# A change to a kernel

A Trainium2 kernel in raw Bass for eight cores. Each change is traced through the code before it is run; then its result is given, and at the end why.

## The inputs

From the reference program:

~~~python
D_MODEL = 1024
BATCH = 4
SEQ = 4096
DEPTH = 2
GRID_W = 64
CTX_LEN = 256
POOL_WIDTH = 512
POOL_GROUPS = 4
POOL_GROUP_DIM = POOL_WIDTH // POOL_GROUPS
POOL_WINDOWS = (2, 4, 8, 16)
N_HEADS = 8
N_KV_HEADS = 2
HEAD_DIM = 64
Q_GROUP = N_HEADS // N_KV_HEADS
ATTN_WIDTH = N_HEADS * HEAD_DIM
KV_WIDTH = N_KV_HEADS * HEAD_DIM
MIX_WIDTH = POOL_WIDTH + ATTN_WIDTH
PROJ_WIDTH = POOL_WIDTH + ATTN_WIDTH + 2 * KV_WIDTH
WINDOW = 128
BLOCK = 128
ROPE_BASE = 10000.0
ROPE_AXIS_DIM = HEAD_DIM // 2
D_FF = 2816
N_MOD = 9
EPS = 1e-6
NEG_INF = -1e30
def setup_inputs(seed: int = 0) -> dict:
    key = jax.random.key(seed)
    ks = jax.random.split(key, 24)
    f32 = jnp.float32
    nrm = lambda k, shape, s: jax.random.normal(k, shape, f32) * s
    gain = lambda k, shape: 1.0 + 0.1 * jax.random.normal(k, shape, f32)
    return {
        "x": nrm(ks[0], (BATCH, SEQ, D_MODEL), 1.0),
        "c": nrm(ks[1], (BATCH, D_MODEL), 1.0),
        "ctx": nrm(ks[2], (BATCH, CTX_LEN, D_MODEL), 1.0),
        "c_ctx": nrm(ks[3], (D_MODEL,), 1.0),
        "w_mod": nrm(ks[4], (DEPTH, D_MODEL, N_MOD * D_MODEL), D_MODEL ** -0.5),
        "b_mod": nrm(ks[5], (DEPTH, N_MOD * D_MODEL), 0.02),
        "norm_ffn1": gain(ks[6], (DEPTH, D_MODEL)),
        "w_ffn1_in": nrm(ks[7], (DEPTH, D_MODEL, 2 * D_FF), D_MODEL ** -0.5),
        "w_ffn1_out": nrm(ks[8], (DEPTH, D_FF, D_MODEL), D_FF ** -0.5),
        "norm_mix": gain(ks[9], (DEPTH, D_MODEL)),
        "w_in": nrm(ks[10], (DEPTH, D_MODEL, PROJ_WIDTH), D_MODEL ** -0.5),
        "w_pool": nrm(ks[11], (DEPTH, POOL_GROUPS, POOL_GROUP_DIM, POOL_GROUP_DIM), POOL_GROUP_DIM ** -0.5),
        "pool_scale": gain(ks[12], (DEPTH, POOL_WIDTH)),
        "sink": nrm(ks[13], (DEPTH, N_HEADS), 1.0),
        "w_out": nrm(ks[14], (DEPTH, MIX_WIDTH, D_MODEL), MIX_WIDTH ** -0.5),
        "norm_ffn2": gain(ks[15], (DEPTH, D_MODEL)),
        "w_ffn2_in": nrm(ks[16], (DEPTH, D_MODEL, 2 * D_FF), D_MODEL ** -0.5),
        "w_ffn2_out": nrm(ks[17], (DEPTH, D_FF, D_MODEL), D_FF ** -0.5),
        "norm_final": gain(ks[18], (D_MODEL,)),
    }
~~~

## The kernel

This version passes the check below. Parts that the changes do not touch are left out, as marked.

~~~python
import numpy as np
from contextlib import ExitStack
import concourse.bass as bass
import concourse.mybir as mybir
from concourse.bass_utils import run_bass_kernel_spmd
F32 = mybir.dt.float32
BF16 = mybir.dt.bfloat16
AF = mybir.ActivationFunctionType
ALU = mybir.AluOpType
D = 1024
DFF = 2816
NJ = DFF // 128
# ... lines 13 to 15 left out
NCOL = 2560
# ... lines 17 to 19 left out
DEPTH = 2
# ... lines 21 to 27 left out
class Arena:
# ... lines 29 to 31 left out
    def view(self, off, dtype, shape):
        esz = 4 if dtype == F32 else 2
        n = int(np.prod(shape))
        assert off % 4 == 0 and off + n * esz <= self.nbytes, (off, n, esz, self.nbytes)
        ap = self.t[:, off // 4: off // 4 + (n * esz + 3) // 4]
        if dtype != F32:
            ap = ap.bitcast(dtype)
        if len(shape) == 2:
            ap = ap.rearrange("p (a b) -> p a b", a=shape[0])
        elif len(shape) == 3:
            ap = ap.rearrange("p (a b c) -> p a b c", a=shape[0], b=shape[1])
        return ap
def subtiles(n, step=512):
    out, off = [], 0
    while off < n:
        m = min(step, n - off)
        out.append((off, m))
        off += m
    return out
class Step:
    def __init__(self, kind):
        self.kind = kind
class Signal:
    def __init__(self, handle):
        self.sem, self.count = handle, 0
    def tick(self, by=1):
        self.count += by
        return self.sem, self.count
    def now(self):
        return (self.sem, self.count) if self.count else None
# ... lines 62 to 64 left out
    def lacks(self, ev):
        if ev is None or self.least.get(ev[0].name, 0) >= ev[1]:
            return False
        self.least[ev[0].name] = ev[1]
        return True
def build():
    nc = bass.Bass("TRN2", target_bir_lowering=False)
    es = ExitStack()
    with es:
        def din(name, shape):
            return nc.dram_tensor(name, list(shape), F32, kind="ExternalInput").ap()
        xT = din("xT", [128, 8, NCOL])
        cT = din("cT", [128, 8, 2])
        wmod = din("wmod", [DEPTH, 72, 128, 8 * 128])
# ... lines 79 to 82 left out
        wo = din("wo", [DEPTH, 2, 8, 128, NJ * 128])
# ... lines 84 to 93 left out
        A = Arena(nc, es, 212480, "arena")
# ... lines 95 to 103 left out
        hT = alloc(F32, [8, NCOL], dma=True)
        cTs = alloc(F32, [8, 2])
        bm_l = [alloc(F32, [72]) for _ in range(2)]
        gn_l = [alloc(F32, [3, 8]) for _ in range(2)]
# ... lines 108 to 110 left out
        sc = alloc(BF16, [8, 2])
        modraw_l = [alloc(F32, [72, 2]) for _ in range(2)]
        Amod_l = [alloc(F32, [3, 8, 2]) for _ in range(2)]
# ... lines 114 to 119 left out
        rstd = alloc(F32, [512])
        pos[0] = (pos[0] + 511) // 512 * 512
        PH2 = pos[0]
        nTb = alloc(BF16, [8, 1280], dma=True)
        gTb = alloc(BF16, [NJ, 1280], dma=True)
        NAB, NWO, NWM = 3, 2, 3
        wo_s = [alloc(BF16, [NJ, 128], dma=True) for i in range(NWO)]
        wab_s = [alloc(BF16, [2, 8, 128], dma=True) for i in range(NAB)]
# ... lines 128 to 133 stand in the diff
        cst = [alloc(F32, [2, 256]) for _ in range(2)]
        rt = [alloc(F32, [256]) for _ in range(2)]
        band = alloc(BF16, [4, 552])
        assert pos[0] <= PH2 + 20480
        pos[0] = PH2 + 20480
        wou = alloc(BF16, [8, D])
# ... lines 140 to 160 left out
        assert pos[0] <= A.nbytes, pos[0]
        ps = [es.enter_context(nc.psum_tensor("ps%d" % i, [128, 512], F32)) for i in range(8)]
        PA, PB, PY, PSS, PM = (0, 1), (2, 3), (4, 5), 6, 7
        SBANKS, PVBANKS, FILL = (0, 1, 2), (3, 4), (5, 6, 7)
        signals = {}
        def signal(name):
# ... lines 167 to 173 stand in the diff
        out_sent = [signal("out_sent%d" % k) for k in range(8)]
        vec_in, c_in, sinkf_in, consts_set, silu_c = [signal(s) for s in ("vec_in", "c_in", "sinkf_in", "consts_set", "silu_c")]
        mod_mm, mod_added, mod_set = signal("mod_mm"), signal("mod_added"), signal("mod_set")
        squared, sq_added, summed, logged, rstd_set = [signal(s) for s in ("squared", "sq_added", "summed", "logged", "rstd_set")]
        times, normed = signal("times"), signal("normed")
        a_full, b_full, silu_done, gated = signal("a_full"), signal("b_full"), signal("silu_done"), signal("gated")
        out_full, resid_added = signal("out_full"), signal("resid_added")
        gain_times, fin_dve, fin_pool = signal("gain_times"), signal("fin_dve"), signal("fin_pool")
# ... lines 182 to 191 left out
        plan = []
        def step(kind):
            st = Step(kind)
            plan.append(st)
            return st
        turn = {}
        def next_of(name, n):
            turn[name] = turn.get(name, -1) + 1
            return turn[name] % n
        emptied = [None] * 8
        h_final = {}
        def h_when(k, c0, n):
# ... lines 204 to 210 stand in the diff
        def deal(main, side):
            side = list(side)
            total, done = len(side), 0
            for i, f in enumerate(main):
                f()
                while done < total and done * len(main) < (i + 1) * total:
                    side[done]()
                    done += 1
            run(side[done:])
        def nothing():
            pass
# ... lines 222 to 229 stand in the diff
                out.append(lambda m=m: mod_finish(l, m))
            return out
# ... lines 232 to 242 stand in the diff
            emptied[PM] = mod_added_at[l, m] = mod_added.tick(2)
            if m % 3 == 2:
# ... lines 245 to 250 stand in the diff
            st.added = mod_added_at[l, 3 * i + 1]
            st.one_added = mod_set.tick(2)
            scaled_ready[l, i] = mod_set.tick(2)
        def mod_gate(l, i):
            st = step("mod_gate")
# ... lines 256 to 261 left out
        def square_step(k, c0, n, where=0):
# ... lines 263 to 276 left out
        def rms_step(n, added, bank, where=0):
# ... lines 278 to 284 left out
        def norm_tile(l, i, c0, n, dst, bank):
            tile = {}
            def square(k):
                tile["added"] = square_step(k, c0, n)
            def rms():
                tile["rstd"] = rms_step(n, tile["added"], bank())
# ... lines 291 to 297 stand in the diff
                st.dst, st.dst_free = dst, nT_free.get(dst[0], ())
                tmp_free[st.slot] = normed_at[dst] = normed.tick()
            tile["square"] = [lambda k=k: square(k) for k in range(8)]
            tile["rms"] = rms
            tile["scale"] = [lambda k=k, a=a, m=m, s=s: scale(k, a, m, s)
                             for k in range(8) for (a, m, s) in colset_ranges(c0, n)]
            return tile
        normed_at = {}
        def chain(tiles):
            out = []
            for t in range(len(tiles) + 1):
                sq = list(tiles[t]["square"]) if t < len(tiles) else [nothing, nothing]
                out += sq[:2]
                rest = sq[2:]
                if t:
                    out.append(tiles[t - 1]["rms"])
                    for f in tiles[t - 1]["scale"]:
                        out.append(f)
                        if rest:
                            out.append(rest.pop(0))
                out += rest
            return out
# ... lines 320 to 326 left out
        ab_free, wo_free, sa_free = [None] * NAB, [None] * NWO, [None] * 2
        g_at, g_free = {}, {}
        def seg_tiles(l, i, c0, sn):
            return [norm_tile(l, i, c0 + off, n, ("nT", off), lambda: PSS) for (off, n) in subtiles(sn)]
        slot_of = {}
        def load_ab_of(l, f, si, j):
            ld = step("load_ab")
            ld.l, ld.f, ld.j = l, f, j
# ... lines 335 to 341 stand in the diff
            def one_slot():
                count["slot"] += 1
                while count["done"] < len(extra) and count["done"] * slots < count["slot"] * len(extra):
                    extra[count["done"]]()
                    count["done"] += 1
            for si, (c0, sn) in enumerate(segs):
# ... lines 348 to 355 stand in the diff
                    st.slot, st.loaded = slot_of[l, f, si, j]
                    st.ready = normed_at["nT", off]
                    st.p = next_of("p", 2)
                    st.a_free, st.b_free = emptied[PA[st.p]], emptied[PB[st.p]]
                    st.a_full, st.b_full = a_full.tick(), b_full.tick()
                    st.sa_free, st.g_free = sa_free[st.p], g_free.get(off)
                    emptied[PA[st.p]] = st.silu = silu_done.tick()
# ... lines 363 to 378 stand in the diff
                            side[emitted]()
                            emitted += 1
                run(side[emitted:])
                if lastseg:
# ... lines 383 to 409 stand in the diff
            resid(st, c0 + off, n)
            if on_out[0]:
                on_out[0](d, c0 + off, n)
        cs_free, cs_at, fill_turn = [None, None], {}, [0]
        utok_free, utok_at, k_at, v_at, q_at = [None] * 6, {}, {}, {}, {}
# ... lines 415 to 421 left out
        def mix_norm(l, h):
            c0, n = half_cols(h, l)
            return norm_tile(l, 1, c0, n, ("nTt%d" % (h % 2), 0), fill_bank)
# ... lines 425 to 592 left out
        def weave(units, fill, side, side_from=0.0):
            total = sum(c for c, _ in fill) or 1.0
            done, fi, si = 0.0, 0, 0
            n = max(len(units), 1)
            for ui in range(n):
                if units:
                    unit(*units[ui])
                while fi < len(fill) and done + 0.5 * fill[fi][0] <= total * (ui + 1) / n:
                    done += fill[fi][0]
                    fill[fi][1]()
                    fi += 1
                    share = (done / total - side_from) / (1.0 - side_from)
                    while not units and si < len(side) and si < share * len(side):
                        side[si]()
                        si += 1
                share = ((ui + 1) / n - side_from) / (1.0 - side_from)
                while units and si < len(side) and si < share * len(side):
                    side[si]()
                    si += 1
            for c, f in fill[fi:]:
                f()
            run(side[si:])
        def mix(l, nxt):
            last = l == DEPTH - 1
            first = 1 if last else 0
# ... lines 618 to 623 left out
            def kv(h):
                return [(0.96, lambda: proj_v(l, h))] + [(0.88, lambda g=g: proj_k(l, h, g)) for g in range(2)]
            def us(h):
                return [(1.72, lambda tb=tb: proj_u(l, h, tb)) for tb in range(1 if last and h == 9 else 2)]
            def qs(h):
                return [(0.88, lambda c=c: proj_q(l, h, c)) for c in range(4)]
            def pools(h):
                return [(0.5, lambda p=p: pool(l, h, p, 1 if h == 9 else 2)) for p in range(2)]
            def outs(h, half):
                n = 128 if h == 9 else 256
                return [(0.0, lambda: settle(half))] + [(0.88 if n == 256 else 0.5, lambda d=d: mix_out(l, h, d, n, half)) for d in range(8)]
            fuses = [(0.43, lambda g=g: fuse(l, g)) for g in range(4)]
            scales = [(0.0, pool_weights)]
            nT_free["nT"] = None
# ... lines 638 to 657 stand in the diff
                else:
# ... lines 659 to 666 stand in the diff
                    load_cs(l, h + 2)
                    side = chain([mix_norm(l, h + 2)])
                weave(units, fill, side, side_from)
            run([f for _, f in outs(end, halves[end])])
            wo_free[:] = [out_full.now()] * NWO
        def mix_leave(l):
# ... lines 673 to 680 stand in the diff
                tile["added"] = square_step(k, c0, n)
                gain(k)
            def gain(k):
                st = step("gain")
                st.k, st.c0, st.n = k, c0, n
                st.squared = squared.now()
                tile["gain", k] = gain_times.tick()
            def rms():
                tile["rstd"] = rms_step(n, tile["added"], PSS)
            def scale(k, eng="dve"):
                st = step("final")
                st.k, st.c0, st.n, st.rstd, st.gain, st.eng, st.where = k, c0, n, tile["rstd"], tile["gain", k], eng, 0
# ... lines 693 to 696 left out
            tile["square"] = [lambda k=k: square(k) for k in range(8)]
            tile["rms"] = rms
            tile["scale"] = [lambda k=k: scale(k) for k in range(8)]
            return tile
        def final_last(tiles):
# ... lines 702 to 708 left out
            def finish():
                for w, (c0, n) in enumerate(tiles):
                    state["rstd", w] = rms_step(n, state["added", w], (PSS, PM)[w], w)
                for w, (c0, n) in enumerate(tiles):
                    for k in range(8):
                        st = step("final")
                        st.k, st.c0, st.n, st.rstd, st.gain, st.where = k, c0, n, state["rstd", w], state["gain", w, k], w
                        st.eng = "pool" if k % 3 == 2 else "dve"
# ... lines 717 to 746 stand in the diff
        def watch():
            on_out[0] = on_row
        def fin_first():
            return chain([final_tile(256, 512), final_tile(768, 512)])
        ffn(1, 1, 2, [(256, 1024), (1280, 1024)], in_extra=fin_first() + [watch])
        finish()
        def tensor_program(e):
# ... lines 754 to 756 left out
            for st in plan:
                if st.kind == "mod_chunk":
                    if st.c == 0:
                        if waited.lacks(st.bank_free):
                            e.wait_ge(*st.bank_free)
                    if waited.lacks(st.loaded):
                        e.wait_ge(*st.loaded)
# ... lines 764 to 769 stand in the diff
                        e.wait_ge(*st.bank_free)
                    if waited.lacks(st.added):
                        e.wait_ge(*st.added)
                    e.matmul(ps[st.bank][:, 0:st.n], ones, (sumb, sumb2)[st.where][:, 0:st.n],
                             start=True, stop=True).then_inc(summed.sem, 1)
                elif st.kind == "ffn_in":
                    if waited.lacks(st.loaded):
                        e.wait_ge(*st.loaded)
# ... lines 778 to 781 left out
                    for k in range(8):
                        mm = e.matmul(ps[PA[st.p]][:, 0:st.n], wab_s[st.slot][:, 0, k, :],
                                      nTb[:, k, st.off:st.off + st.n], start=(k == 0), stop=(k == 7))
                    mm.then_inc(a_full.sem, 1)
                    if waited.lacks(st.b_free):
                        e.wait_ge(*st.b_free)
                    for k in range(8):
                        mm = e.matmul(ps[PB[st.p]][:, 0:st.n], wab_s[st.slot][:, 1, k, :],
                                      nTb[:, k, st.off:st.off + st.n], start=(k == 0), stop=(k == 7))
                    mm.then_inc(b_full.sem, 1)
                elif st.kind == "ffn_out":
                    if waited.lacks(st.loaded):
                        e.wait_ge(*st.loaded)
                    if waited.lacks(st.g):
                        e.wait_ge(*st.g)
                    if waited.lacks(st.bank_free):
                        e.wait_ge(*st.bank_free)
                    for j in range(NJ):
                        mm = e.matmul(ps[st.bank][:, 0:st.n], wo_s[st.slot][:, j, :],
                                      gTb[:, j, st.off:st.off + st.n], start=(j == 0), stop=(j == NJ - 1))
                    mm.then_inc(out_full.sem, 1)
                elif st.kind == "proj_v":
# ... lines 804 to 807 left out
                    if waited.lacks(st.bank_free):
                        e.wait_ge(*st.bank_free)
                    for tb in range(st.nb):
                        for k in range(8):
                            mm = e.matmul(ps[st.bank][:, tb * 128:(tb + 1) * 128], nTt[st.b][:, k, tb * 128:(tb + 1) * 128],
                                          w_in[:, k, 512:640], start=(k == 0), stop=(k == 7))
                    mm.then_inc(v_full.sem, 1)
                elif st.kind == "proj_k":
                    if waited.lacks(st.bank_free):
                        e.wait_ge(*st.bank_free)
                    for k in range(8):
                        mm = e.matmul(ps[st.bank][:, 0:st.n], w_in[:, k, 640 + 128 * st.g:768 + 128 * st.g],
                                      nTt[st.b][:, k, 0:st.n], start=(k == 0), stop=(k == 7))
                    mm.then_inc(k_full.sem, 1)
                elif st.kind == "proj_u":
                    if waited.lacks(st.bank_free):
                        e.wait_ge(*st.bank_free)
                    for k in range(8):
                        mm = e.matmul(ps[st.bank][:, :], nTt[st.b][:, k, st.tb * 128:(st.tb + 1) * 128],
                                      w_in[:, k, 0:512], start=(k == 0), stop=(k == 7))
                    mm.then_inc(u_full.sem, 1)
                elif st.kind == "proj_q":
                    if waited.lacks(st.bank_free):
                        e.wait_ge(*st.bank_free)
                    for k in range(8):
                        mm = e.matmul(ps[st.bank][:, 0:st.n], w_in[:, k, 896 + 128 * st.c:1024 + 128 * st.c],
                                      nTt[st.b][:, k, 0:st.n], start=(k == 0), stop=(k == 7))
                    mm.then_inc(q_full.sem, 1)
                elif st.kind == "pool":
# ... lines 837 to 842 left out
                    for gi in range(2):
                        g = 2 * st.p + gi
                        for si, (blk, table, t0, o, m) in enumerate(st.srcs):
                            m = min(m, st.n - o)
                            mm = e.matmul(ps[st.bank][:, 256 * gi + o:256 * gi + o + m],
# ... lines 848 to 888 left out
                elif st.kind == "mix_out":
# ... lines 890 to 899 left out
                    for c in range(8):
                        mm = e.matmul(ps[st.bank][:, 0:st.n], wou[:, c, st.d * 128:(st.d + 1) * 128],
                                      mixcat[st.b][:, c, 0:st.n], start=(c == 0), stop=(c == 7))
                    mm.then_inc(out_full.sem, 1)
        def scalar_program(e):
# ... lines 905 to 908 left out
            for st in plan:
# ... lines 910 to 917 left out
                elif st.kind == "rms":
# ... lines 919 to 921 left out
                    op = e.activation(r, ps[st.bank][:, 0:st.n], AF.Ln, bias=epsb[:, 0:1],
                                      scale=1.0 / D).then_inc(logged.sem, 1)
                    if waited.lacks(st.summed):
                        op._wait_ge(*st.summed)
                    op = e.activation(r, r, AF.Exp, scale=-0.5).then_inc(rstd_set.sem, 1)
                    if waited.lacks(st.logged):
                        op._wait_ge(*st.logged)
                elif st.kind == "scale":
                    if waited.lacks(st.mod):
                        e.wait_ge(*st.mod)
# ... lines 932 to 934 left out
                    to, off = {"nT": nTb, "nTt0": nTt[0], "nTt1": nTt[1]}[st.dst[0]], st.dst[1]
                    op = e.activation(to[:, st.k, off + st.off:off + st.off + st.n], tmp_s[st.slot][:, 0:st.n], AF.Identity,
                                      bias=modraw_l[st.l][:, 24 * st.i + st.k, st.s:st.s + 1],
                                      scale=Amod_l[st.l][:, st.i, st.k, st.s:st.s + 1]).then_inc(normed.sem, 1)
                    if waited.lacks(st.times):
                        op._wait_ge(*st.times)
                elif st.kind == "ffn_in":
                    if waited.lacks(st.sa_free):
                        e.wait_ge(*st.sa_free)
                    op = e.activation(sa_s[st.p][:, 0:st.n], ps[PA[st.p]][:, 0:st.n], AF.Silu).then_inc(silu_done.sem, 1)
# ... lines 945 to 953 left out
                elif st.kind == "proj_v":
# ... lines 955 to 959 left out
                    if waited.lacks(st.full):
                        op._wait_ge(*st.full)
                elif st.kind == "score":
                    if waited.lacks(st.pt_free):
                        e.wait_ge(*st.pt_free)
                    op = e.activation(PT[st.pt], ps[st.bank][:, :], AF.Exp, scale=0.125).then_inc(exped.sem, 1)
                    if waited.lacks(st.full):
                        op._wait_ge(*st.full)
                elif st.kind == "attend":
# ... lines 969 to 971 left out
                    op = e.activation(rcp[rows, :], ps[st.bank][rows, :], AF.Ln).then_inc(pv_logged.sem, 1)
                    if waited.lacks(st.full):
                        op._wait_ge(*st.full)
                    op = e.activation(rcp[rows, :], rcp[rows, :], AF.Exp, scale=-1.0).then_inc(recip_set.sem, 1)
                    if waited.lacks(st.logged):
                        op._wait_ge(*st.logged)
                elif st.kind == "gain":
                    if waited.lacks(st.squared):
                        e.wait_ge(*st.squared)
                    e.activation(hT[:, st.k, st.c0:st.c0 + st.n], hT[:, st.k, st.c0:st.c0 + st.n], AF.Identity,
                                 scale=gf[:, st.k:st.k + 1]).then_inc(gain_times.sem, 1)
        def vector_program(e):
# ... lines 984 to 987 left out
            for st in plan:
                if st.kind == "mod_finish":
                    if waited.lacks(st.full):
                        e.wait_ge(*st.full)
                    pmv = ps[PM][:, 16 * st.m:16 * st.m + 16].rearrange("p (m t) -> p m t", t=2)
# ... lines 993 to 998 stand in the diff
                        e.wait_ge(*st.added)
                    for t in range(2):
                        e.tensor_scalar(Amod[:, i, :, t], modraw[:, (3 * i + 1) * 8:(3 * i + 2) * 8, t], 1.0, None,
                                        ALU.add).then_inc(mod_set.sem, 1)
                    if waited.lacks(st.one_added):
                        e.wait_ge(*st.one_added)
                    for t in range(2):
                        e.tensor_tensor(Amod[:, i, :, t], Amod[:, i, :, t], gn_l[st.l][:, i, :],
                                        ALU.mult).then_inc(mod_set.sem, 1)
                elif st.kind == "mod_gate":
                    if waited.lacks(st.added):
                        e.wait_ge(*st.added)
                    e.tensor_scalar(gate_l[st.l][:, st.i], modraw_l[st.l][:, (3 * st.i + 2) * 8:(3 * st.i + 3) * 8, :],
                                    0.5 if st.i != 1 else 1.0, None, ALU.mult).then_inc(mod_set.sem, 1)
                elif st.kind == "scale":
                    if waited.lacks(st.rstd):
                        e.wait_ge(*st.rstd)
                    op = e.tensor_tensor(tmp_s[st.slot][:, 0:st.n], hT[:, st.k, st.a:st.a + st.n],
                                         rstd[:, st.off:st.off + st.n], ALU.mult).then_inc(times.sem, 1)
                    if waited.lacks(st.slot_free):
                        op._wait_ge(*st.slot_free)
                elif st.kind == "ffn_in":
                    if waited.lacks(st.b_full):
                        e.wait_ge(*st.b_full)
                    if waited.lacks(st.g_free):
                        e.wait_ge(*st.g_free)
                    op = e.tensor_tensor(gTb[:, st.j, st.off:st.off + st.n], sa_s[st.p][:, 0:st.n], ps[PB[st.p]][:, 0:st.n],
                                         ALU.mult).then_inc(gated.sem, 1)
                    if waited.lacks(st.silu):
                        op._wait_ge(*st.silu)
                elif st.kind in ("ffn_out", "mix_out"):
                    if waited.lacks(st.gate):
                        e.wait_ge(*st.gate)
                    if waited.lacks(st.full):
                        e.wait_ge(*st.full)
                    for (a, m, s) in st.parts:
                        o = a - st.c0
                        e.scalar_tensor_tensor(hT[:, st.d, a:a + m], ps[st.bank][:, o:o + m],
                                               gate_l[st.l][:, st.i, st.d, s:s + 1], hT[:, st.d, a:a + m],
                                               ALU.mult, ALU.add).then_inc(resid_added.sem, 1)
# ... lines 1039 to 1042 left out
                elif st.kind == "pool_weights":
# ... lines 1044 to 1047 left out
                    for g in range(4):
                        e.tensor_scalar(wplTs_h[st.loads.tb][:, g, :], wplT_h[st.loads.tb][:, g, :],
                                        psc_h[st.loads.tb][:, g:g + 1], None, ALU.mult).then_inc(wpl_scaled.sem, 1)
                elif st.kind == "fuse":
                    if waited.lacks(st.full):
                        e.wait_ge(*st.full)
                    for hf in range(2):
                        e.tensor_copy(wou[:, st.g, hf * 512:(hf + 1) * 512], ps[st.banks[hf]][:, :]).then_inc(fused.sem, 1)
                elif st.kind == "proj_k":
# ... lines 1057 to 1061 left out
                    op = e.tensor_tensor(rt[0][:, 0:n], ps[st.bank][:, 0:n], cs[:, 0, 0:n], ALU.mult).then_inc(roped.sem, 1)
                    if waited.lacks(st.full):
                        op._wait_ge(*st.full)
                    for (to, fr) in ((0, 64), (64, 0)):
                        e.tensor_tensor(rt[1][to:to + 64, 0:n], ps[st.bank][fr:fr + 64, 0:n], cs[to:to + 64, 1, 0:n],
                                        ALU.mult).then_inc(roped.sem, 1)
                    op = e.tensor_tensor(kT[:, st.g, st.c0:st.c0 + n], rt[0][:, 0:n], rt[1][:, 0:n],
                                         ALU.add).then_inc(k_set.sem, 1)
                    if waited.lacks(st.roped):
                        op._wait_ge(*st.roped)
                elif st.kind == "proj_u":
                    if waited.lacks(st.utok_free):
                        e.wait_ge(*st.utok_free)
                    op = e.tensor_copy(utok[st.blk % 6], ps[st.bank][:, :]).then_inc(u_set.sem, 1)
                    if waited.lacks(st.full):
                        op._wait_ge(*st.full)
                elif st.kind == "proj_q":
# ... lines 1079 to 1083 left out
                    if waited.lacks(st.full):
                        e.wait_ge(*st.full)
                    for hh in range(2):
                        q = ps[st.bank][64 * hh:64 * hh + 64, 0:n]
                        for part in range(2):
                            rows = slice(64 * part, 64 * part + 64)
                            e.tensor_tensor(qT[st.b][rows, 2 * st.c + hh, 0:n], q, cs[rows, part, 0:n],
                                            ALU.mult).then_inc(q_set.sem, 1)
                elif st.kind == "pool":
# ... lines 1093 to 1097 left out
                    if waited.lacks(st.full):
                        op._wait_ge(*st.full)
                elif st.kind == "cover":
# ... lines 1101 to 1103 left out
                    op = e.tensor_tensor(p, p, mask_s[:, st.mask, :].unsqueeze(1).broadcast_to([128, 4, 128]),
                                         ALU.mult).then_inc(masked.sem, 1)
                    if waited.lacks(st.exped):
                        op._wait_ge(*st.exped)
                elif st.kind == "attend":
                    rows, den = slice(64 * st.g, 64 * st.g + 64), slice(64 - 64 * st.g, 128 - 64 * st.g)
                    if waited.lacks(st.full):
                        e.wait_ge(*st.full)
                    if waited.lacks(st.out_free):
                        e.wait_ge(*st.out_free)
                    op = e.tensor_tensor(mixcat[st.b][rows, 4:8, st.qc:st.qc + 128],
                                         ps[st.bank][rows, :].rearrange("p (h q) -> p h q", h=4),
                                         rcp[den, :].rearrange("p (h q) -> p h q", h=4), ALU.mult).then_inc(att_set.sem, 1)
                    if waited.lacks(st.recip):
                        op._wait_ge(*st.recip)
                elif st.kind == "final" and st.eng == "dve":
                    r = (rstd, tmp_s[0])[st.where]
                    if waited.lacks(st.rstd):
                        e.wait_ge(*st.rstd)
                    if waited.lacks(st.gain):
                        e.wait_ge(*st.gain)
                    e.tensor_tensor(hT[:, st.k, st.c0:st.c0 + st.n], hT[:, st.k, st.c0:st.c0 + st.n], r[:, 0:st.n],
                                    ALU.mult).then_inc(fin_dve.sem, 1)
# ... lines 1127 to 1133 stand in the diff
                                ).then_inc(wm_in[st.slot].sem, 16)
                elif st.kind == "load_ab":
                    if waited.lacks(st.slot_free):
                        e.wait_ge(*st.slot_free)
                    e.dma_start(out=wab_s[st.slot], in_=wab[st.l, st.f, st.j].rearrange("p (a k c) -> p a k c", a=2, k=8)
                                ).then_inc(wab_in[st.slot].sem, 16)
                elif st.kind == "load_wo":
                    if waited.lacks(st.slot_free):
                        e.wait_ge(*st.slot_free)
                    e.dma_start(out=wo_s[st.slot], in_=wo[st.l, st.f, st.d].rearrange("p (j c) -> p j c", j=NJ)
                                ).then_inc(wo_in[st.slot].sem, 16)
                elif st.kind == "square" and st.k > 0:
# ... lines 1146 to 1151 left out
                    op = e.tensor_tensor(to[:, 0:st.n], total[:, 0:st.n], sqf[st.slot][:, 0:st.n],
                                         ALU.add).then_inc(sq_added.sem, 1)
# ... lines 1154 to 1171 left out
                elif st.kind == "final" and st.eng == "pool":
                    r = (rstd, tmp_s[0])[st.where]
                    if waited.lacks(st.rstd):
                        e.wait_ge(*st.rstd)
                    if waited.lacks(st.gain):
                        e.wait_ge(*st.gain)
                    e.tensor_tensor(hT[:, st.k, st.c0:st.c0 + st.n], hT[:, st.k, st.c0:st.c0 + st.n], r[:, 0:st.n],
                                    ALU.mult).then_inc(fin_pool.sem, 1)
        def sync_program(e):
            waited = Waited()
            e.dma_start(out=cTs, in_=cT).then_inc(c_in.sem, 16)
            for st in plan:
                if st.kind == "opening":
                    for k in range(8):
                        e.dma_start(out=hT[:, k, 0:512], in_=xT[:, k, 0:512]).then_inc(x_in[k].sem, 16)
                    for l in range(2):
                        e.dma_start(out=bm_l[l], in_=bmod[l]).then_inc(vec_in.sem, 16)
                        e.dma_start(out=gn_l[l], in_=gains[l]).then_inc(vec_in.sem, 16)
                        e.dma_start(out=sinkf_l[l][0:1, :], in_=sinkrow[l]).then_inc(sinkf_in.sem, 16)
                    e.dma_start(out=gf, in_=gfin).then_inc(vec_in.sem, 16)
# ... lines 1192 to 1199 stand in the diff
                    e.dma_start(out=wplT_h[st.tb], in_=wpoolT[st.l]).then_inc(wpl_in.sem, 16)
                    e.dma_start(out=psc_h[st.tb], in_=pscale[st.l]).then_inc(psc_in.sem, 16)
                elif st.kind == "load_cs":
                    if waited.lacks(st.cs_free):
                        e.wait_ge(*st.cs_free)
                    e.dma_start(out=cst[st.b][:, :, 0:st.n], in_=csT[:, :, st.c0:st.c0 + st.n]).then_inc(cs_in[st.b].sem, 16)
# ... lines 1206 to 1210 left out
            for k in range(8):
                e.wait_ge(*out_sent[k].now())
# ... lines 1213 to 1224 left out
def prep_shared(inp):
# ... lines 1226 to 1232 left out
    wab, wo = [], []
# ... lines 1234 to 1314 left out
    for core in range(8):
# ... lines 1316 to 1320 left out
    for core in range(8):
# ... lines 1322 to 1326 left out
~~~

## The check

Each version is built for the chip and then run in the instruction-level simulator with its race detector on. The run must end, and the outputs must be finite and agree with the reference within bounds. A version can fail by a data race, a semaphore race, a deadlock, NaN or inf, wrong values, a read of memory that it has not written, or a refusal by the build. The simulator fills memory that was never written with NaN and refuses most reads of bytes that still belong to an earlier tile.

## Change 1, to the kernel above

~~~diff
--- before.py
+++ after.py
@@ -128,6 +128,7 @@
         sa_s = [alloc(F32, [512], dma=True) for i in range(2)]
         wm_s = [alloc(BF16, [8, 128], dma=True) for i in range(NWM)]
         assert pos[0] <= A.nbytes, pos[0]
+        wm0_s = [A.view(PH2 + 20480 + 4096 * c, BF16, [2, 8, 128]) for c in range(8)]
         sumb2 = A.view(PH2, BF16, [512])
         pos[0] = PH2
         nTt = [alloc(BF16, [8, 256]) for _ in range(2)]
@@ -167,7 +168,8 @@
             signals[name] = Signal(es.enter_context(nc.semaphore(name)))
             return signals[name]
         x_in = [signal("x_in%d" % k) for k in range(8)]
-        x2_in, x3_in = signal("x2_in"), signal("x3_in")
+        x1_in, x2_in, x3_in = signal("x1_in"), signal("x2_in"), signal("x3_in")
+        wm0_in = [signal("wm0_in%d" % c) for c in range(8)]
         wab_in = [signal("wab_in%d" % s) for s in range(NAB)]
         wo_in = [signal("wo_in%d" % s) for s in range(NWO)]
         wm_in = [signal("wm_in%d" % s) for s in range(NWM)]
@@ -204,7 +206,7 @@
             when = [h_final[k, b] for b in range(c0 // 128, (c0 + n + 127) // 128) if (k, b) in h_final]
             if when:
                 return max(when, key=lambda ev: ev[1])
-            return (x_in[k].sem, 16) if c0 + n <= 512 else (x2_in.sem, 16) if c0 + n <= 1280 else (x3_in.sem, 16)
+            return (x_in[k].sem, 16) if c0 + n <= 512 else (x1_in.sem, 16) if c0 + n <= 1024 else (x2_in.sem, 16) if c0 + n <= 1280 else (x3_in.sem, 16)
         def run(fs):
             for f in fs:
                 f()
@@ -222,8 +224,17 @@
         wm_free = [None] * NWM
         pm = {}
         scaled_ready, gate_ready, mod_added_at = {}, {}, {}
+        wm_queue, wm_loaded = [], {}
+        def mod_fetch():
+            if wm_queue:
+                st = step("mod_fetch")
+                st.l, st.idx = wm_queue.pop(0)
+                st.slot = next_of("wm", NWM)
+                st.slot_free = wm_free[st.slot]
+                wm_loaded[st.l, st.idx] = st.slot, wm_in[st.slot].tick(16)
         def mod_steps(l, ms):
             out = []
+            wm_queue.extend((l, 8 * m + c) for m in ms for c in range(8))
             for m in ms:
                 for c in range(8):
                     out.append(lambda m=m, c=c: mod_chunk(l, m, c))
@@ -232,11 +243,10 @@
         def mod_chunk(l, m, c):
             st = step("mod_chunk")
             st.l, st.idx, st.c = l, 8 * m + c, c
-            st.slot = next_of("wm", NWM)
-            st.slot_free = wm_free[st.slot]
-            st.loaded = wm_in[st.slot].tick(16)
+            st.slot, st.loaded = wm_loaded[l, st.idx]
             st.bank_free = emptied[PM]
             wm_free[st.slot] = pm["full"] = mod_mm.tick()
+            mod_fetch()
         def mod_finish(l, m):
             st = step("mod_finish")
             st.l, st.m, st.full = l, m, pm["full"]
@@ -245,6 +255,13 @@
                 mod_gate(l, m // 3)
             elif (l, m // 3 * 3) in mod_added_at and (l, m // 3 * 3 + 1) in mod_added_at:
                 mod_scale(l, m // 3)
+        def mod_first(c):
+            st = step("mod_first")
+            st.c, st.loaded = c, wm0_in[c].tick(16)
+            st.full = mod_mm.tick()
+            st.one_added = mod_added.tick(2)
+            scaled_at[c] = mod_set.tick()
+        scaled_at = {}
         def mod_scale(l, i):
             st = step("mod_scale")
             st.l, st.i = l, i
@@ -291,7 +308,7 @@
             def scale(k, a, m, s):
                 st = step("scale")
                 st.l, st.i, st.k, st.a, st.n, st.s, st.off = l, i, k, a, m, s, a - c0
-                st.rstd, st.mod = tile["rstd"], scaled_ready[l, i]
+                st.rstd, st.mod = tile["rstd"], scaled_at[k] if (l, i) == (0, 0) else scaled_ready[l, i]
                 st.slot = next_of("tmp", 2)
                 st.slot_free = tmp_free[st.slot]
                 st.times = norm_at["rstd"] = times.tick()
@@ -335,7 +352,7 @@
             ld.slot = next_of("ab", NAB)
             ld.slot_free = ab_free[ld.slot]
             slot_of[l, f, si, j] = ld.slot, wab_in[ld.slot].tick(16)
-        def ffn(l, f, i, segs, begin=(), after=(), extra=(), in_extra=(), then=None):
+        def ffn(l, f, i, segs, begin={}, after=(), extra=(), in_extra=(), then=None, skew=2):
             extra = list(extra)
             slots = NJ * len(segs) + sum(8 * len(subtiles(sn)) for (_, sn) in segs[:-1])
             count = {"slot": 0, "done": 0}
@@ -348,8 +365,13 @@
                 sts = subtiles(sn)
                 lastseg = si + 1 == len(segs)
                 side = list(in_extra) if lastseg else []
-                def load_ab(j, l=l, f=f, si=si):
-                    load_ab_of(l, f, si, j)
+                planned = {}
+                def load_ahead():
+                    for j in range(NJ):
+                        if (l, f, si, j) not in slot_of:
+                            if j >= NAB and planned.get(j - NAB, 0) < len(sts):
+                                return
+                            load_ab_of(l, f, si, j)
                 def ffn_in(j, off, n):
                     st = step("ffn_in")
                     st.off, st.n, st.j = off, n, j
@@ -363,16 +385,19 @@
                     emptied[PB[st.p]] = sa_free[st.p] = g_at[off] = gated.tick()
                     ab_free[st.slot] = st.b_full
                     nT_free["nT"] = (st.b_full,)
-                order = [(j, off, n) for (off, n) in sts for j in range(2)]
-                order += [(j, off, n) for j in range(2, NJ) for (off, n) in sts]
+                order = [(j, off, n) for (off, n) in sts for j in range(skew)]
+                order += [(j, off, n) for j in range(skew, NJ) for (off, n) in sts]
                 emitted = 0
                 for pos_, (j, off, n) in enumerate(order):
-                    if (l, f, si, j) not in slot_of:
-                        load_ab(j)
+                    load_ahead()
                     ffn_in(j, off, n)
-                    if si == 0 and pos_ < 2:
-                        cut = len(begin) // 2
-                        run(begin[:cut] if pos_ == 0 else begin[cut:])
+                    planned[j] = planned.get(j, 0) + 1
+                    load_ahead()
+                    if j == NJ - 4 and planned[j] == 1:
+                        load_wo(l, f, 0)
+                        load_wo(l, f, 1)
+                    if si == 0:
+                        run(begin.get(pos_, ()))
                     if (pos_ + 1) % len(sts) == 0:
                         one_slot()
                         while emitted < len(side) and emitted * NJ * len(sts) < (pos_ + 1) * len(side):
@@ -383,27 +408,27 @@
                     run(extra[count["done"]:])
                     count["done"] = len(extra)
                 nxt = list(after) if lastseg else chain(seg_tiles(l, i, *segs[si + 1]))
-                def out_piece(d, ti, off, n, c0=c0, si=si, ahead=not lastseg):
+                def out_piece(d, ti, off, n, c0=c0, si=si, ahead=not lastseg, last_ti=len(sts) - 1):
                     ffn_out(l, f, i, d, ti, off, n, c0)
-                    if ti == 0 and d in (2, 3) and ahead:
-                        load_ab_of(l, f, si + 1, d - 2)
-                    if ti == 0 and d in (2, 3) and not ahead and then:
-                        load_ab_of(*then, 0, d - 2)
+                    if ti == last_ti and d + 2 < 8:
+                        load_wo(l, f, d + 2)
+                    if ti == last_ti and d in (1, 2, 3) and (ahead or then):
+                        load_ab_of(*((l, f, si + 1) if ahead else (*then, 0)), d - 1)
                     one_slot()
                 deal([lambda d=d, ti=ti, off=off, n=n: out_piece(d, ti, off, n)
                       for d in range(8) for ti, (off, n) in enumerate(sts)], nxt)
         wo_now = {}
         on_out = [None]
+        def load_wo(l, f, d):
+            ld = step("load_wo")
+            ld.l, ld.f, ld.d = l, f, d
+            ld.slot = next_of("wo", NWO)
+            ld.slot_free = wo_free[ld.slot]
+            wo_now[d] = ld.slot, wo_in[ld.slot].tick(16)
         def ffn_out(l, f, i, d, ti, off, n, c0):
-            if ti == 0:
-                ld = step("load_wo")
-                ld.l, ld.f, ld.d = l, f, d
-                ld.slot = next_of("wo", NWO)
-                ld.slot_free = wo_free[ld.slot]
-                wo_now["slot"], wo_now["loaded"] = ld.slot, wo_in[ld.slot].tick(16)
             st = step("ffn_out")
             st.l, st.i, st.d, st.off, st.n, st.c0 = l, i, d, off, n, c0 + off
-            st.slot, st.loaded, st.g = wo_now["slot"], wo_now["loaded"], g_at[off]
+            st.slot, st.loaded, st.g = *wo_now[d], g_at[off]
             st.bank = PY[next_of("py", 2)]
             st.bank_free = emptied[st.bank]
             st.full = wo_free[st.slot] = g_free[off] = out_full.tick()
@@ -638,20 +663,19 @@
             if last:
                 run([f for _, f in kv(0)])
                 load_cs(l, 2)
-                weave([], kv(1) + us(1) + scales + qs(1), chain([mix_norm(l, 2)]))
+                weave([], kv(1) + qs(1) + us(1) + scales, chain([mix_norm(l, 2)]))
             else:
-                run([f for _, f in kv(0) + us(0) + qs(0)])
+                run([f for _, f in kv(0) + qs(0) + us(0)])
             end = 8 if last else 9
             halves = {}
             for h in range(first, end + 1):
                 halves[h], items = items_of(l, h)
                 units = [(l, it, kb, mask) for (it, kb, mask) in items]
                 side, fill, side_from = [], [], 0.0
-                if h < 9 and not (last and h == 0):
-                    fill += kv(h + 1) + us(h + 1)
+                if h < 9:
+                    fill += kv(h + 1) + (qs(h + 1) if h + 1 <= end else []) + us(h + 1)
                 if h == end - 1 and not last:
-                    fill += pools(h) + qs(h + 1)
-                    fill += outs(h - 1, halves[h - 1]) + pools(h + 1)
+                    fill += pools(h) + outs(h - 1, halves[h - 1]) + pools(h + 1)
                 elif h == end:
                     fill += (pools(h) if last else []) + [(0.0, lambda: mix_leave(l))] + outs(h - 1, halves[h - 1])
                     side, side_from = nxt(), 0.35 if last else 0.05
@@ -659,8 +683,6 @@
                     if h > first:
                         fill += outs(h - 1, halves[h - 1])
                     fill += pools(h)
-                    if h + 1 <= end:
-                        fill += qs(h + 1)
                 if h == first:
                     fill += ([] if last else scales) + fuses
                 if h + 2 <= 9:
@@ -673,8 +695,10 @@
             nT_free["nT"] = (nT_free["nTt0"][0], nT_free["nTt1"][0], mx["pool_last"], cs_free[0], cs_free[1], rt_free[0])
             ab_free[:] = [mx["pool_last"]] * NAB
             wm_free[:] = [mx["pool_last"]] * NWM
-            load_ab_of(l, 1, 0, 0)
-            load_ab_of(l, 1, 0, 1)
+            for j in range(3):
+                load_ab_of(l, 1, 0, j)
+            if l == 0:
+                run([mod_fetch] * 3)
         def final_tile(c0, n):
             tile = {}
             def square(k):
@@ -717,30 +741,35 @@
                         st.scaled = (fin_dve if st.eng == "dve" else fin_pool).tick()
                         out_sent[k].tick(16)
             return on_row, finish
+        def x_later(tile, after):
+            st = step("x_later")
+            st.tile, st.after = tile, after
+            (x1_in, x2_in, x3_in)[tile].tick(16)
         step("opening")
-        mods_first = mod_steps(0, [1, 0])
-        run(mods_first[:11])
-        x_later = step("x_later")
-        x_later.tile, x_later.after = 0, plan[-2].loaded
-        x2_in.tick(16)
-        run(mods_first[11:])
-        load_ab_of(0, 0, 0, 0)
-        load_ab_of(0, 0, 0, 1)
-        run(chain(seg_tiles(0, 0, 0, 512)))
-        def x_rest():
-            st = step("x_later")
-            st.tile, st.after = 1, b_full.now()
-            x3_in.tick(16)
+        for j in range(3):
+            load_ab_of(0, 0, 0, j)
+        first, second, third = [norm_tile(0, 0, c0, n, ("nT", c0), lambda: PSS) for (c0, n) in subtiles(1280)]
+        run(first["square"])
+        for c in range(8):
+            mod_first(c)
+            if c == 5:
+                x_later(0, wm0_in[c].now())
+                x_later(1, wm0_in[c].now())
+                first["rms"]()
+            if c >= 5:
+                run(first["scale"][2 * (c - 5 if c < 7 else 2):2 * (c - 4 if c < 7 else 8)])
+        later = chain([second, third])
         mods0 = mod_steps(0, [2, 4, 3, 5, 7, 6, 8])
-        mods0.insert(9, x_rest)
+        run([mod_fetch] * 3)
+        mods0.insert(9, lambda: x_later(2, b_full.now()))
+        mods1 = [mod_steps(1, [1, 0, 2]), mod_steps(1, [4, 3, 5, 7, 6, 8])]
         ffn(0, 0, 0, [(0, 1280), (1280, 1280)], extra=mods0,
-            begin=chain([norm_tile(0, 0, 512, 512, ("nT", 512), lambda: PSS),
-                         norm_tile(0, 0, 1024, 256, ("nT", 1024), lambda: PSS)]),
+            begin={0: later[:10], 2: later[10:20], 3: later[20:25], 5: later[25:]}, skew=3,
             after=[lambda: mix_enter(0)] + chain([mix_norm(0, 0), mix_norm(0, 1)]))
         mix(0, lambda: chain(seg_tiles(0, 2, 0, 1280)))
-        ffn(0, 1, 2, [(0, 1280), (1280, 1152)], extra=mod_steps(1, [1, 0, 2]), then=(1, 0),
+        ffn(0, 1, 2, [(0, 1280), (1280, 1152)], extra=mods1[0], then=(1, 0),
             after=chain(seg_tiles(1, 0, 0, 1280)))
-        ffn(1, 0, 0, [(0, 1280), (1280, 1152)], extra=mod_steps(1, [4, 3, 5, 7, 6, 8]),
+        ffn(1, 0, 0, [(0, 1280), (1280, 1152)], extra=mods1[1],
             after=[lambda: mix_enter(1)] + chain([mix_norm(1, 0), mix_norm(1, 1)]))
         mix(1, lambda: chain(seg_tiles(1, 2, 256, 1024)))
         on_row, finish = final_last([(1280, 512), (1792, 512)])
@@ -764,6 +793,14 @@
                     for k in range(8):
                         mm = e.matmul(ps[PM][:, 2 * st.idx:2 * st.idx + 2], wm_s[st.slot][:, k, :], sc[:, k, :],
                                       start=(k == 0), stop=(k == 7))
+                    mm.then_inc(mod_mm.sem, 1)
+                elif st.kind == "mod_first":
+                    if waited.lacks(st.loaded):
+                        e.wait_ge(*st.loaded)
+                    for m in range(2):
+                        for k in range(8):
+                            mm = e.matmul(ps[PM][:, 16 * m + 2 * st.c:16 * m + 2 * st.c + 2], wm0_s[st.c][:, m, k, :],
+                                          sc[:, k, :], start=(k == 0), stop=(k == 7))
                     mm.then_inc(mod_mm.sem, 1)
                 elif st.kind == "rms":
                     if waited.lacks(st.bank_free):
@@ -993,6 +1030,16 @@
                     for t in range(2):
                         e.tensor_tensor(modraw_l[st.l][:, 8 * st.m:8 * st.m + 8, t], pmv[:, :, t],
                                         bm_l[st.l][:, 8 * st.m:8 * st.m + 8], ALU.add).then_inc(mod_added.sem, 1)
+                elif st.kind == "mod_first":
+                    if waited.lacks(st.full):
+                        e.wait_ge(*st.full)
+                    for m in range(2):
+                        e.tensor_scalar(modraw_l[0][:, 8 * m + st.c, :], ps[PM][:, 16 * m + 2 * st.c:16 * m + 2 * st.c + 2],
+                                        bm_l[0][:, 8 * m + st.c:8 * m + st.c + 1], None, ALU.add).then_inc(mod_added.sem, 1)
+                    if waited.lacks(st.one_added):
+                        e.wait_ge(*st.one_added)
+                    e.tensor_scalar(Amod_l[0][:, 0, st.c, :], modraw_l[0][:, 8 + st.c, :], 1.0, gn_l[0][:, 0, st.c:st.c + 1],
+                                    ALU.add, ALU.mult).then_inc(mod_set.sem, 1)
                 elif st.kind == "mod_scale":
                     modraw, Amod, i = modraw_l[st.l], Amod_l[st.l], st.i
                     if waited.lacks(st.added):
@@ -1127,7 +1174,11 @@
         def gpsimd_program(e):
             waited = Waited()
             for st in plan:
-                if st.kind == "mod_chunk":
+                if st.kind == "opening":
+                    for c in range(8):
+                        e.dma_start(out=wm0_s[c].rearrange("p m k c -> p m (k c)"),
+                                    in_=wmod[0, c:c + 9:8].rearrange("m p x -> p m x")).then_inc(wm0_in[c].sem, 16)
+                elif st.kind == "mod_fetch":
                     if waited.lacks(st.slot_free):
                         e.wait_ge(*st.slot_free)
                     e.dma_start(out=wm_s[st.slot], in_=wmod[st.l, st.idx].rearrange("p (k c) -> p k c", k=8)
@@ -1192,8 +1243,8 @@
                 elif st.kind == "x_later":
                     if waited.lacks(st.after):
                         e.wait_ge(*st.after)
-                    a, b = ((512, 1280), (1280, 2560))[st.tile]
-                    e.dma_start(out=hT[:, :, a:b], in_=xT[:, :, a:b]).then_inc((x2_in, x3_in)[st.tile].sem, 16)
+                    a, b = ((512, 1024), (1024, 1280), (1280, 2560))[st.tile]
+                    e.dma_start(out=hT[:, :, a:b], in_=xT[:, :, a:b]).then_inc((x1_in, x2_in, x3_in)[st.tile].sem, 16)
                 elif st.kind == "mix_load":
                     if waited.lacks(st.out_read):
                         e.wait_ge(*st.out_read)
~~~

### Trace

1. The hunks in order.
- Hunk 1: `wm0_s`, eight 4096-byte bf16 views starting at PH2+20480.
- Hunk 2: semaphores `x1_in` and `wm0_in[0..7]`.
- Hunk 3: `h_when` gains the bound 1024.
- Hunks 4 and 5: `wm_queue`, `mod_fetch`; `mod_chunk` takes its slot from `wm_loaded`.
- Hunk 6: `mod_first`, `scaled_at`.
- Hunk 7: `scale` uses `scaled_at[k]` for (0, 0).
- Hunks 8 and 9: `begin` becomes a dict by position, `skew`, `load_ahead`, early `load_wo`.
- Hunk 10: `load_wo` split from `ffn_out`; three wab loads ahead.
- Hunk 11: `qs` moves before `us`.
- Hunk 12: `mix_leave` loads three wab and fetches three wm.
- Hunk 13: new opening order, `begin={0:…,2:…,3:…,5:…}`, `mods1`.
- Hunks 14 to 17: tensor, vector, gpsimd and sync code for these steps.

2. Views and the opening DMA. `nTb` takes 8·1280·2 = 20480 bytes from PH2, so `wm0_s` lies at PH2+20480 to PH2+53248, inside `gTb` (56320 bytes). Could a `gTb` write hit weights still being read? Vector performs all eight `mod_first` steps, each after `e.wait_ge(*st.full)`, before any `ffn_in` write. That closes it. `wmod[0, c:c+9:8]` selects c and c+8 (7 and 15 for the last), and the f32 to bf16 cast is issued from gpsimd, where the Trainium skill (DMA: Bandwidth & Descriptors) places casts.

3. `mod_first` arithmetic. The columns `16 * m + 2 * st.c` equal 2·(8m+c), as in `mod_chunk`. `one_added` is 2(c+1) and vector increments twice per c. `mod_set` ticks once and is incremented once. The values agree.

4. PM bank in the opening. Does anything keep tensor's c+1 matmul away from vector's read of c? Tensor waits only for `st.loaded`, that is `wm0_in[c]`, and `emptied[PM]` is not touched by `mod_first`. Vector reads `ps[PM]` after `mod_mm` ≥ c+1, while c+1 may already be writing the same bank at other columns. The Trainium skill (PSUM) says accesses of two engines to one bank × quadrant at the same time collide even at disjoint columns. The DMAs are about 1 MiB apart, so real overlap is only possible; vector lags most at c = 6, behind the `scale` steps. This stays open as a possible fault.

5. `first["scale"]` slices: c=5 runs [0:2], c=6 [2:4], c=7 [4:16]. All entries are covered, and each `scaled_at[k]` is assigned before use. The later `mod_chunk` sees `bank_free` None, but tensor has by then waited on `normed` of tile 0, which follows `mod_set` 8. Closed.

6. `begin` against the order. `subtiles(1280)` gives (0,512), (512,512), (1024,256). With skew 3, positions 0–2 are off 0 with j 0,1,2; positions 3–5 are off 512; positions 6–8 are off 1024. The loop calls `ffn_in(j, off, n)` first and `run(begin.get(pos_, ()))` afterwards.

Expanding `chain([second, third])`:
- 0–7 are the squares of second.
- 8, 9 are squares of third; 10 is the rms of second.
- From 11 on, scale and square alternate: s0 at 11, s1 at 13, s2 at 15, s3 at 17, s4 at 19, s5 at 21, s6 at 23, s7 at 24.
- 25 and 26 are `nothing`, then the rms and scales of third.

This takes one colset range per k in columns 512–1023; more ranges would only put the scales later.

After position 0, `later[:10]` runs; after position 2, `later[10:20]`. So before position 3 only s0 to s4 of the second tile are planned. `later[20:25]`, which holds s5, s6 and s7, runs after position 3.

7. What position 3 reads. `st.ready = normed_at["nT", off]` with off 512 holds the tick of s4, since each scale overwrites the entry. No KeyError arises. Tensor then runs `for k in range(8)` over `nTb[:, k, st.off:st.off + st.n]`, so k = 5, 6, 7 at columns 512:1024 are read.

Could s5 land first anyway? At planning, `ffn_in` sets `nT_free["nT"] = (st.b_full,)`, and s5 is planned after it with `st.dst_free` = b_full of position 3. The scalar wait lines 932–934 are left out. If they honour `dst_free`, s5 comes after the read on every schedule. Nothing printed puts s5 before it.

Who else wrote those bytes? They are PH2 + 2560k + 1024 to + 2048, k = 5..7. `wm0_s` starts at PH2+20480, above them. `sumb2`, at PH2, takes 1024 bytes, and the mix buffers belong to later steps. So the first read finds bytes that no shown instruction wrote, which the simulator fills with NaN. This is a definite fault.

The third tile's pieces `later[25:]` run after position 5, before position 6, so that tile is whole.

8. `load_ahead`. j=3 waits for `planned[0] == 3`, reached at position 6; slot 0 then carries `ab_free` from j0 at off 1024. Next segment: 22 mod 3 = 1, so j0 takes slot 1, last used by j=19, already planned. Each slot has its reader's tick. `load_wo` for d+2 follows the last tile of d, so `wo_free` is d's last `out_full`. Both close.

9. The wm ring. `mod_steps` extends `wm_queue` when called, and both `mods1` lists are built before `ffn(0, 0, 0, …)` runs. Three fetches precede it, and each of the 56 chunks in `mods0` ends with `mod_fetch()`, giving 59 fetches. Numbers 56, 57, 58 are layer 1's idx 8, 9, 10 in slots 2, 0, 1; fetch 56 has `wm_in[2]` value 19·16 = 304. `mix_leave(0)` resets `wm_free` to `pool_last` and runs three more: numbers 59, 60, 61, again in slots 2, 0, 1.

Does fetch 59 wait for the chunk reading fetch 56? No: that chunk comes in `ffn(0, 1, 2)`, after it. Idx 11 therefore overwrites idx 8's slot before that chunk reads it, while tensor waits only for 304. This is a second certain fault, a data race, but much later.

10. Remaining hunks. For `last`, `first` is 1, so dropping the h == 0 exclusion has no effect; `qs(h + 1)` is planned once per h ≤ end. `x_later` tiles 0, 1, 2 match their semaphores and `h_when` bounds. The qT slot lines are left out.

11. Weighing. The bank overlap in the opening comes earliest but depends on timing, or on how the detector treats disjoint columns. The short-planned tile at position 3 is met on every schedule, in the first projection, well before the wm ring fault. The forecast is a read of never-written `nTb` columns at `ffn_in` position 3; its NaN could instead be reported as such, and a race is the next likeliest form.

Verdict before the run: it reads memory that it has not written, or goes out of bounds (chance of passing: 3 in 100).

### Result

The version failed with a data race.

~~~text
PsumBankConflict: PSUM bank conflict (core 0): DVE READ(ps7) and the earlier PE WRITE(ps7) both use PSUM bank 7, partitions 0-31, and nothing orders them: the earlier instruction is PE instruction #129 and engine DVE is only synchronized with PE instructions through #16.
Prior Instruction I-185 :  PE Matmult out=[dt.float32@ps7_set+30:[[512, 128], [1, 2]]] in=[dt.bfloat16@arena_set+41678:[[106240, 128], [1, 2]], dt.bfloat16@arena_set+75904:[[106240, 128], [1, 128]]] start_tensor_calc=False stop_tensor_calc=True tile_size=(128, 128) tile_position=(0, 0)  update:S[mod_mm]++1
Current Instruction I-22057 : DVE TensorScalarPtr out=[dt.float32@arena_set+20848:[[53120, 128], [1, 2]]] in=[dt.float32@ps7_set:[[512, 128], [1, 2]], dt.float32@arena_set+20496:[[53120, 128], [1, 1]]] op0=AluOpType.add reverse0=False op1=AluOpType.bypass reverse1=False apply_transpose=False is_tensor_scalar_addr=False is_scalar_tensor_tensor=False is_tensor_tensor_scan=False negate_second_output=False  update:S[mod_added]++1
Prior Instruction Traceback:
  File 
~~~

## Trying a fix

Step 4 found it: PE #129 writes `ps7` column 30 (c = 7, m = 1), while DVE, synchronized through #16, reads column 0 (c = 0). `mod_first` needs a `bank_free` wait. Steps 7 and 9 hold too: early tile reads and layer 1 weight fetches are also mended.

~~~diff
--- before.py
+++ after.py
@@ -259,6 +259,7 @@
             st = step("mod_first")
             st.c, st.loaded = c, wm0_in[c].tick(16)
+            st.bank_free = emptied[PM]
             st.full = mod_mm.tick()
-            st.one_added = mod_added.tick(2)
+            emptied[PM] = st.one_added = mod_added.tick(2)
             scaled_at[c] = mod_set.tick()
         scaled_at = {}
@@ -763,8 +764,8 @@
         run([mod_fetch] * 3)
         mods0.insert(9, lambda: x_later(2, b_full.now()))
+        ffn(0, 0, 0, [(0, 1280), (1280, 1280)], extra=mods0,
+            begin={0: later[:10], 1: later[10:20], 2: later[20:25], 5: later[25:]}, skew=3,
+            after=[lambda: mix_enter(0)] + chain([mix_norm(0, 0), mix_norm(0, 1)]))
         mods1 = [mod_steps(1, [1, 0, 2]), mod_steps(1, [4, 3, 5, 7, 6, 8])]
-        ffn(0, 0, 0, [(0, 1280), (1280, 1280)], extra=mods0,
-            begin={0: later[:10], 2: later[10:20], 3: later[20:25], 5: later[25:]}, skew=3,
-            after=[lambda: mix_enter(0)] + chain([mix_norm(0, 0), mix_norm(0, 1)]))
         mix(0, lambda: chain(seg_tiles(0, 2, 0, 1280)))
         ffn(0, 1, 2, [(0, 1280), (1280, 1152)], extra=mods1[0], then=(1, 0),
@@ -796,4 +797,6 @@
                     mm.then_inc(mod_mm.sem, 1)
                 elif st.kind == "mod_first":
+                    if waited.lacks(st.bank_free):
+                        e.wait_ge(*st.bank_free)
                     if waited.lacks(st.loaded):
                         e.wait_ge(*st.loaded)
~~~

Each `mod_first` matmul group now waits for the two vector reads of the one before, and every wait points back in the plan, so no cycle arises. All second-tile scales precede position 3. Layer 0 fetches exactly 56 chunks, and layer 1 starts in `mix_leave`. The counts stay matched. What remains is risk in left-out lines, chiefly the buffers behind the moved `qs` and the earlier weight loads. Chance of passing: 80 in 100.

The patched version passed the check.

The pass confirms that the three mends work together; no run tested the `begin` split or the moved `mods1` alone, and the patched version was not run on a chip. The patch cures the fault: each `mod_first` read is ordered before the next group's matmuls. It gives up their overlap with that read, which groups in separate free banks would keep. That every wait points back in the plan rests partly on left-out lines.

## Why change 1 failed

The rule that decides the case, in the message and on the Trainium skill's PSUM page, is per bank and quadrant, not per column: two engines' accesses need an order between them even at disjoint columns. In the kernel before the change, `mod_chunk` at c==0 waited for `emptied[PM]`, set by `mod_finish`, and the read waited for the group's last chunk. A run on a chip could go wrong too: the page measures wrong reads and error 1004 for overlapping accesses. Whether they overlap there is not run.

The trace in hindsight. Step 4 found the place, quoted the single wait and the right rule, then left it open as no more than a possible fault: "real overlap is only possible" from DMAs about 1 MiB apart, and "vector lags most at c = 6". The checker asks whether anything orders the pair; the missing wait was already the answer. The pair reported is not the one at c = 6 either, but group 0's read with group 7's write. Step 11 then ranked a later fault first, although the eight `mod_first` steps are planned ahead of any `ffn_in`. Step 1 numbers 17 hunks where the diff has 19 (the early `load_wo` stands in the tenth); the argument does not rest on that count.

The recount of step 7 holds: `later[10:20]` ends with s4, so nothing printed makes the writes of k = 5..7 come before position 3 reads them. Step 9's 59 fetches and value 304 hold as well. Both are faults by the printed code, shown by no run. The patched version has neither: `2: later[20:25]` puts s5 to s7 before position 3, and `mods1` is built after the first `ffn`, so fetching stops at 56 until `mix_leave(0)`.

To carry over. When a change splits one group of PSUM writes and its read into several on the same bank, look for an order, by one wait or a chain of waits, from each read to the next matmul into the same bank and quadrant. If there is none, rank it as an unordered pair whatever the columns or expected timing.
